# A change to a kernel

A Trainium2 kernel in Tile. Each change is traced through the code before it is run; then its result is given, and at the end why.

## The inputs

From the reference program:

~~~python
D_MODEL = 1024
BATCH = 1
SEQ = 256
DEPTH = 1
ATTN_HEADS = 8
ATTN_WIDTH = D_MODEL // 2
ATTN_HEAD_DIM = ATTN_WIDTH // ATTN_HEADS
MLSTM_HEADS = 4
MLSTM_WIDTH = D_MODEL - ATTN_WIDTH
MLSTM_HEAD_DIM = MLSTM_WIDTH // MLSTM_HEADS
IN_COLS = 3 * ATTN_WIDTH + 2 * MLSTM_WIDTH
CONV_WIDTH = 4
MLSTM_CHUNK = 64
MOBA_BLOCK = 256
MOBA_TOPK = 3
MOBA_QCHUNK = 32
D_FF = ((8 * D_MODEL // 3 + 127) // 128) * 128
N_MOD = 9
EPS = 1e-6
kernel_name = 'hymba_moba_mlstm_macaron_adaln'
_first_inputs = setup_inputs
_narrow_inputs = setup_inputs
~~~

The reference program's inputs, by name, type and shape:

~~~text
x: float32 [1, 256, 1024]
c: float32 [1, 1024]
w_ada: float32 [1, 1024, 9216]
b_ada: float32 [1, 9216]
ffn1_norm: float32 [1, 1024]
ffn1_w_gate: float32 [1, 1024, 2816]
ffn1_w_up: float32 [1, 1024, 2816]
ffn1_w_down: float32 [1, 2816, 1024]
mix_norm: float32 [1, 1024]
w_in: float32 [1, 1024, 2560]
conv_w: float32 [1, 4, 512]
conv_b: float32 [1, 512]
w_q_m: float32 [1, 4, 128, 128]
w_k_m: float32 [1, 4, 128, 128]
w_v_m: float32 [1, 4, 128, 128]
w_if: float32 [1, 1536, 8]
b_if: float32 [1, 8]
mlstm_norm: float32 [1, 512]
mlstm_skip: float32 [1, 512]
attn_norm: float32 [1, 512]
w_out: float32 [1, 1024, 1024]
ffn2_norm: float32 [1, 1024]
ffn2_w_gate: float32 [1, 1024, 2816]
ffn2_w_up: float32 [1, 1024, 2816]
ffn2_w_down: float32 [1, 2816, 1024]
final_norm: float32 [1024]
~~~

## The kernel

This version passes the check below.

~~~python
from contextlib import ExitStack
import numpy as np
import concourse.bass as bass
import concourse.tile as tile
from concourse import mybir
from concourse._compat import with_exitstack
from concourse.masks import make_identity
F32 = mybir.dt.float32
F32R = mybir.dt.float32r
BF16 = mybir.dt.bfloat16
AF = mybir.ActivationFunctionType
ALU = mybir.AluOpType
AX = mybir.AxisListType
P = 128
T = 256
D = 1024
ND = 8
NF = 22
W = T + 2
NH = 4
AH = 8
EPS = 1e-6
NEG = -1e30
C_BADA = 0
C_N1 = 72
C_N2 = 80
C_N3 = 88
C_NF = 96
C_CW = 104
C_CB = 120
C_MN = 124
C_SK = 128
C_AN = 132
C_BIF = 136
NSM = 137
TC = {"schedule_with_timeline_sim": True}
class Ordered:
    def __init__(self, tc, eng):
        self.tc, self.eng, self.on = tc, eng, False
    def __getattr__(self, name):
        f = getattr(self.eng, name)
        def call(*a, **k):
            r = f(*a, **k)
            return self.tc.keep_in_program_order(r) if self.on else r
        return call
@with_exitstack
def layer(ctx: ExitStack, tc: tile.TileContext, i, out: bass.AP):
    nc = tc.nc
    act, dve, pool, pe = (Ordered(tc, e) for e in (nc.scalar, nc.vector, nc.gpsimd, nc.tensor))
    sp = nc.sync
    def ordered(on):
        for e in (act, dve, pool, pe):
            e.on = on
    ordered(True)
    cst = ctx.enter_context(tc.tile_pool(name="cst", bufs=1))
    wp = ctx.enter_context(tc.tile_pool(name="wp", bufs=1))
    tmp = ctx.enter_context(tc.tile_pool(name="tmp", bufs=3))
    psp = ctx.enter_context(tc.tile_pool(name="psp", bufs=1, space=bass.MemoryType.PSUM))
    cnt = [0]
    def nm(s):
        cnt[0] += 1
        return f"{s}_{cnt[0]}"
    BANKS = {"b": 2, "m": 2, "a": 4}
    def bank(tag):
        return psp.tile([P, 512], F32, tag=tag, name=nm("ps" + tag), bufs=BANKS[tag])
    def t256(tag="t", dt=F32, bufs=2):
        return tmp.tile([P, T], dt, tag=tag, name=nm(tag), bufs=bufs)
    def as32(ap):
        return ap.bitcast(F32)
    def const(shape, dt, name):
        return cst.tile(shape, dt, tag=name, name=name)
    def dma(out, in_):
        return tc.keep_in_program_order(sp.dma_start(out, in_))
    def tables(name):
        tc.keep_in_program_order(act.preload_act_table_set(name))
    c_row = wp.tile([1, D], F32, tag="ada", name="c_row", bufs=3)
    x_sb = const([P, ND, T], F32, "x")
    sm = const([P, NSM], F32, "sm")
    dma(c_row, i["c"])
    dma(x_sb[:, 0:4], i["x"][:, 0:4])
    dma(x_sb[:, 4:8], i["x"][:, 4:8])
    dma(sm, i["small"])
    ones_m = const([P, P], F32, "ones_m")
    dve.memset(ones_m, 1.0 / D)
    eps_t = const([P, 1], F32, "eps")
    dve.memset(eps_t, EPS)
    tables("natural_log_exp_and_others")
    zeros = wp.tile([P, 512], F32, tag="prod", name="zeros", bufs=1)
    dve.memset(zeros, 0.0)
    ones_r = const([P, P], F32R, "ones_r")
    dve.tensor_scalar(ones_r, ones_m, float(D), None, ALU.mult)
    c_hl = wp.tile([P, D], F32R, tag="whi", name="c_hl", bufs=5)
    for k in range(2):
        dve.tensor_copy(c_hl[:, k * 512:(k + 1) * 512], zeros)
    c_bc = const([P, D], F32, "c_bc")
    sq = wp.tile([P, 2048], F32, tag="raw", name="sq", bufs=4).rearrange("p (d t) -> p d t", t=T)
    pw = bank("a")
    def warm(n):
        for _ in range(n):
            pe.matmul(pw[:, 0:P], ones_m, ones_m, start=True, stop=True)
    warm(9)
    act.activation(c_hl[0:1], c_row, AF.Copy)
    dve.tensor_tensor(c_hl[32:33], c_row, as32(c_hl[0:1]), ALU.subtract)
    pc = [bank("m") for _ in range(2)]
    for k in range(2):
        pe.matmul(pc[k], ones_r, c_hl[:, k * 512:(k + 1) * 512], start=True, stop=True)
    warm(2)
    act.activation(c_bc[:, 0:512], pc[0], AF.Copy)
    dve.tensor_tensor(sq[:, 0:4], x_sb[:, 0:4], x_sb[:, 0:4], ALU.mult)
    dve.tensor_tensor(sq[:, 0:2], sq[:, 0:2], sq[:, 2:4], ALU.add)
    act.activation(sq[:, 4:8], x_sb[:, 4:8], AF.Square)
    act.activation(c_bc[:, 512:1024], pc[1], AF.Copy)
    dve.tensor_tensor(sq[:, 4:6], sq[:, 4:6], sq[:, 6:8], ALU.add)
    ident = const([P, P], F32, "ident")
    make_identity(nc, ident)
    ident_b = const([P, P], BF16, "ident_b")
    make_identity(nc, ident_b)
    maskq = const([P, P], BF16, "maskq")
    pool.memset(maskq, 0.0)
    pool.affine_select(out=maskq, in_=maskq, compare_op=ALU.is_ge, fill=NEG, base=0,
                       pattern=[[-1, P]], channel_multiplier=1)
    maskt = const([P, T], F32, "maskt")
    pool.memset(maskt, 0.0)
    pool.affine_select(out=maskt, in_=maskt, compare_op=ALU.is_ge, fill=NEG, base=0,
                       pattern=[[1, T]], channel_multiplier=-1)
    ohc = const([P, NH, NH], F32, "ohc")
    pool.memset(ohc, 0.0)
    for h in range(NH):
        pool.memset(ohc[:, h, h:h + 1], 1.0)
    oh32 = const([36, NH, P], F32, "oh32")
    pool.memset(oh32, 0.0)
    for base in (0, 32):
        pool.affine_select(out=oh32, in_=oh32, compare_op=ALU.not_equal, fill=1.0, base=base,
                           pattern=[[1, NH], [0, P]], channel_multiplier=-1)
    ohr = const([36, NH, P], F32R, "ohr")
    dve.tensor_copy(ohr, oh32)
    SP = 1024
    chunks = [i["gu1"][n] for n in range(NF)]
    chunks += [i["dn1"][n] for n in range(11)]
    chunks += [i["wxm"][n] for n in range(2)]
    chunks += [i["wqk"][0], i["wqk"][1], i["wv"][0], i["wqk"][2], i["wqk"][3], i["wv"][1]]
    chunks += [i["wz"][n] for n in range(2)] + [i["wout"][n] for n in range(4)]
    chunks += [i["guA2"][n] for n in range(4)]
    chunks += [i["guB2"][n] for n in range(NF - 3)]
    chunks += [i["dn2"][n] for n in range(11)]
    raws, parts, used = [], [], [0]
    def raw_tile():
        return wp.tile([P, 2048], F32, tag="raw", name=nm("raw"), bufs=4)
    def load_to(n):
        while len(raws) <= min(n, len(chunks) - 1):
            src = chunks[len(raws)]
            n1 = src.shape[-1]
            raw = raw_tile()[:, 0:n1]
            cuts = 1 if len(raws) > 3 else 2
            for k in range(cuts):
                sl = slice(k * n1 // cuts, (k + 1) * n1 // cuts)
                dma(raw[:, sl], src[:, sl])
            raws.append(raw)
    def split_piece():
        if not parts or len(parts[-1]) * SP >= raws[len(parts) - 1].shape[-1]:
            parts.append([])
        raw, w = raws[len(parts) - 1], parts[-1]
        b = len(w) * SP
        m = min(SP, raw.shape[-1] - b)
        hi = wp.tile([P, SP], F32R, tag="whi", name=nm("whi"), bufs=5)
        lo = wp.tile([P, SP], F32R, tag="wlo", name=nm("wlo"), bufs=5)
        src = raw[:, b:b + m]
        act.activation(hi[:, 0:m], src, AF.Copy)
        dve.tensor_tensor(lo[:, 0:m], src, as32(hi[:, 0:m]), ALU.subtract)
        w.append((hi, lo))
    def split_to(n):
        n = min(n, len(chunks) - 1)
        while len(parts) <= n or len(parts[n]) * SP < raws[n].shape[-1]:
            split_piece()
    def weights(ahead=3):
        n = used[0]
        used[0] += 1
        load_to(n + ahead)
        split_to(n + 1)
        return parts[n]
    def part(w, b0, n):
        hi, lo = w[b0 // SP]
        b0 %= SP
        return hi[:, b0:b0 + n], lo[:, b0:b0 + n]
    def mm3(ps, w, b0, xh, xl, start, stop):
        hi, lo = part(w, b0, P)
        pe.matmul(ps, hi, xh, start=start, stop=False, skip_group_check=True)
        pe.matmul(ps, lo, xh, start=False, stop=False, skip_group_check=True)
        pe.matmul(ps, hi, xl, start=False, stop=stop, skip_group_check=True)
    mod = const([P, 72], F32, "mod")
    b1 = const([P, 72], F32, "b1")
    dve.tensor_scalar(b1, sm[:, 0:72], 1.0, None, ALU.add)
    gs = [const([P, ND], F32, f"gs{k}") for k in range(3)]
    sh = [const([P, ND], F32, f"sh{k}") for k in range(3)]
    gt = [const([P, ND], F32, f"gt{k}") for k in range(3)]
    NCOL = [C_N1, C_N2, C_N3]
    def ada(col, on_pool=False):
        t = wp.tile([P, D], F32, tag="ada", name=nm("ada"), bufs=3)
        dma(t, i["ada"][col])
        junk = wp.tile([P, D], BF16, tag="junk", name=nm("junk"), bufs=1)
        dve.scalar_tensor_tensor(junk, t, 1.0, c_bc, ALU.mult, ALU.mult,
                                 accum_out=mod[:, col:col + 1])
    def ada_gate_fin(k):
        s0 = 24 * k + 16
        dve.tensor_tensor(gt[k], mod[:, s0:s0 + 8], b1[:, s0:s0 + 8], ALU.add)
        if k != 1:
            dve.tensor_scalar(gt[k], gt[k], 0.5, None, ALU.mult)
    def scale_fin(k, a=0, b=ND, eng=dve):
        s0 = 24 * k + 8
        if b - a == 1:
            eng.tensor_scalar(gs[k][:, a:b], mod[:, s0 + a:s0 + b], b1[:, s0 + a:s0 + b],
                              sm[:, NCOL[k] + a:NCOL[k] + b], ALU.add, ALU.mult)
            return
        t = tmp.tile([P, ND], F32, tag="fin", name=nm("fin"), bufs=2)
        dve.tensor_tensor(t[:, a:b], mod[:, s0 + a:s0 + b], b1[:, s0 + a:s0 + b], ALU.add)
        dve.tensor_tensor(gs[k][:, a:b], t[:, a:b], sm[:, NCOL[k] + a:NCOL[k] + b], ALU.mult)
    def shift_fin(k, a=0, b=ND, eng=dve):
        s0 = 24 * k
        eng.tensor_tensor(sh[k][:, a:b], mod[:, s0 + a:s0 + b], sm[:, s0 + a:s0 + b], ALU.add)
    def ada_jobs(col, fin):
        r = [lambda on, c=c: ada(col + c, on) for c in range(8)]
        last = r[7]
        r[7] = lambda on: (last(on), fin())
        return r
    def scale_jobs(k):
        return ada_jobs(24 * k + 8, lambda: scale_fin(k))
    def shift_jobs(k):
        return ada_jobs(24 * k, lambda: shift_fin(k))
    def gate_jobs(k):
        return ada_jobs(24 * k + 16, lambda: ada_gate_fin(k))
    def newton(r0, v, shape, tag, eps=EPS):
        q = tmp.tile(shape, F32, tag="nw" + tag, name=nm("nw"), bufs=1)
        dve.scalar_tensor_tensor(q, r0, -0.5, r0, ALU.mult, ALU.mult)
        dve.scalar_tensor_tensor(q, v, eps, q, ALU.add, ALU.mult)
        dve.scalar_tensor_tensor(r0, q, 1.5, r0, ALU.add, ALU.mult)
    def rstd_of(parts, ones=None, tag="m", pre=True, mid=None):
        ps = bank(tag)[:, 0:T]
        for n, s in enumerate(parts):
            pe.matmul(ps, ones_m if ones is None else ones, s, start=(n == 0), stop=(n == len(parts) - 1))
        r = t256("rr", bufs=2)
        l = t256("rl", bufs=1)
        if pre:
            tables("natural_log_exp_and_others")
        act.activation(l, ps, AF.Ln, bias=eps_t)
        act.activation(r, l, AF.Exp, scale=-0.5)
        if mid:
            mid()
        newton(r, ps, [P, T], "x")
        return r
    hh = const([P, ND, W], F32R, "hh")
    hl = const([P, ND, W], F32R, "hl")
    def norm_whole(k, d, r):
        t = const([P, T], F32, "h_whole")
        dve.scalar_tensor_tensor(t, x_sb[:, d], gs[k][:, d:d + 1], r, ALU.mult, ALU.mult)
        act.activation(t, t, AF.Identity, bias=sh[k][:, d:d + 1])
        return t
    def norm_h(k, d, r):
        t = t256("ht", bufs=3)
        dve.scalar_tensor_tensor(t, x_sb[:, d], gs[k][:, d:d + 1], r, ALU.mult, ALU.mult)
        act.activation(hh[:, d, 0:T], t, AF.Identity, bias=sh[k][:, d:d + 1])
        dve.scalar_tensor_tensor(hl[:, d, 0:T], t, sh[k][:, d:d + 1], as32(hh[:, d, 0:T]), ALU.add, ALU.subtract)
    def pre_h(k, d):
        act.activation(hh[:, d, 0:T], x_sb[:, d], AF.Copy, scale=gs[k][:, d:d + 1])
        dve.scalar_tensor_tensor(hl[:, d, 0:T], x_sb[:, d], gs[k][:, d:d + 1], as32(hh[:, d, 0:T]),
                                 ALU.mult, ALU.subtract)
    def pre_shift(k):
        for c in range(2):
            act.activation(hh[:, :, T + c], sh[k], AF.Copy)
            dve.tensor_tensor(hl[:, :, T + c], sh[k], as32(hh[:, :, T + c]), ALU.subtract)
    def hilo(hi, lo, src):
        act.activation(hi, src, AF.Copy)
        dve.tensor_tensor(lo, src, as32(hi), ALU.subtract)
    acc = const([P, T], F32, "acc")
    def add_sq(d, eng):
        s = t256("sq", bufs=3)
        act.activation(s, x_sb[:, d], AF.Square)
        if d == 0:
            eng.tensor_copy(acc, s)
        elif d < ND - 1:
            eng.tensor_tensor(acc, acc, s, ALU.add)
        return s
    def residual(d, ps, g, k):
        dve.scalar_tensor_tensor(x_sb[:, d], ps, g[:, d:d + 1], x_sb[:, d], ALU.mult, ALU.add)
        if k is None:
            s = add_sq(d, pool)
            pool.tensor_scalar(fin_u[0][:, d], x_sb[:, d], sm[:, C_NF + d:C_NF + d + 1], None, ALU.mult)
            return s
        if d == ND - 1:
            s = add_sq(d, pool)
            pre_h(k, d)
        else:
            pre_h(k, d)
            s = add_sq(d, pool)
        return s
    fin_u = [None]
    def finish(gh, gl, ft, g, u):
        s = t256("sl")
        act.activation(s, g, AF.Silu)
        m = t256("gm")
        dve.tensor_tensor(m, s, u, ALU.mult)
        hilo(gh[:, ft], gl[:, ft], m)
    def finish_pre(gh, gl, ft, g, u, r):
        c = tmp.tile([P, 1], F32, tag="col", name=nm("col"), bufs=3)
        act.activation(c, g[:, T:T + 1], AF.Copy)
        t = t256("ht", bufs=3)
        dve.tensor_tensor(t, r, g[:, 0:T], ALU.mult)
        s = t256("sl")
        act.activation(s, t, AF.Silu, bias=c)
        t2 = t256("ht", bufs=3)
        dve.tensor_tensor(t2, r, u[:, 0:T], ALU.mult)
        m = t256("gm")
        dve.scalar_tensor_tensor(m, t2, u[:, T:T + 1], s, ALU.add, ALU.mult)
        hilo(gh[:, ft], gl[:, ft], m)
    ring = ["b", "m", "a", "a", "b", "m", "a", "a"]
    def ffn(k, nxt):
        nfa = 3
        with tc.tile_pool(name=f"g{k}", bufs=1) as gp:
            g2 = gp.tile([P, NF, 2, T], F32R, name=f"g2{k}")
            gh, gl = g2[:, :, 0], g2[:, :, 1]
            if k == 0:
                half = gp.tile([P, 8, 2 * T], F32, name="half")
                def adas(d):
                    ada(d, d > 0)
                    ada(8 + d)
                def fins(d):
                    scale_fin(0, d, d + 1)
                    shift_fin(0, d, d + 1)
                    norm_h(0, d, r1)
                def first(w, ps, x):
                    for ft in range(8):
                        for g in range(2):
                            pe.matmul(ps[ft][:, g * T:(g + 1) * T], w[:, (ft * 2 + g) * P:(ft * 2 + g + 1) * P], x,
                                      start=(g == 0), stop=False, skip_group_check=True)
                def outer(w, ps, d, stop, done=None):
                    for ft in range(8):
                        for g in range(2):
                            mm3(ps[ft][:, g * T:(g + 1) * T], w, (ft * 2 + g) * P, hh[:, d, 0:T], hl[:, d, 0:T],
                                start=False, stop=stop)
                        if done:
                            done(ft)
                def inner(w, f2, pb, d0, stop):
                    for d in range(4):
                        for g in range(2):
                            mm3(pb[:, g * T:(g + 1) * T], w, ((f2 * 4 + d) * 2 + g) * P, hh[:, d0 + d, 0:T],
                                hl[:, d0 + d, 0:T], start=(d == 0 and g == 0), stop=(stop and d == 3))
                def keep(ft):
                    if ft % 2:
                        act.activation(half[:, ft], ps[ft], AF.Copy)
                    else:
                        dve.tensor_copy(half[:, ft], ps[ft])
                ps = [bank(t) for t in ring]
                r1 = rstd_of([sq[:, d] for d in (0, 1, 4, 5)], pre=False,
                             mid=lambda: (warm(16), ada(8), ada(0), load_to(0), scale_fin(0, 0, 1, pool),
                                         shift_fin(0, 0, 1, pool)))
                h0 = norm_whole(0, 0, r1)
                parts.append([raws[0][:, k * SP:(k + 1) * SP] for k in range(2)])
                used[0] += 1
                for d in range(4):
                    ordered(d == 0)
                    if d < 3:
                        adas(d + 1)
                        load_to(d + 1)
                        fins(d + 1)
                        split_to(d + 1)
                        w = parts[d]
                        used[0] += d > 0
                    else:
                        w = weights()
                    if d == 0:
                        first(raws[0], ps, h0)
                    else:
                        outer(w, ps, d, False, keep if d == 3 else None)
                    if d == 1:
                        hilo(hh[:, 0, 0:T], hl[:, 0, 0:T], h0)
                ps = [bank(t) for t in ring]
                for j in range(4):
                    w = weights()
                    adas(4 + j)
                    fins(4 + j)
                    for f2 in range(2):
                        inner(w, f2, ps[2 * j + f2], 0, False)
                for d in range(4, 8):
                    w = weights()
                    if d > 5:
                        side(1, 0)
                    outer(w, ps, d, d == 7)
                late = [lambda ft=ft, pb=pb: finish(gh, gl, 8 + ft, pb[:, 0:T], pb[:, T:2 * T])
                        for ft, pb in enumerate(ps)]
                for j in range(4):
                    late.pop(0)()
                    late.pop(0)()
                    w = weights()
                    side(1, 1)
                    for f2 in range(2):
                        ft = 2 * j + f2
                        pb = bank(ring[ft])
                        inner(w, f2, pb, 4, True)
                        o = half[:, ft]
                        dve.tensor_tensor(o, o, pb, ALU.add)
                        finish(gh, gl, ft, o[:, 0:T], o[:, T:2 * T])
                late = []
                nfa = 16
            else:
                ps = [bank(t) for t in ("b", "b", "a", "a", "a", "a")]
                for d in range(ND):
                    if d % 2 == 0:
                        w = weights()
                    for n in range(6):
                        mm3(ps[n][:, 0:W], w, (d % 2 * 6 + n) * P, hh[:, d], hl[:, d],
                            start=(d == 0), stop=(d == ND - 1))
                    if d == 3:
                        r = rstd_of([acc, nxt_sq[0]])
                late = [lambda ft=ft: finish_pre(gh, gl, ft, ps[2 * ft], ps[2 * ft + 1], r) for ft in range(3)]
            for ft in range(nfa, NF):
                if late:
                    late.pop(0)()
                w = weights()
                if late:
                    late.pop(0)()
                side(*QF[k])
                if k == 0:
                    pb = bank(ring[ft % 8])
                    for d in range(ND):
                        for g in range(2):
                            mm3(pb[:, g * T:(g + 1) * T], w, (d * 2 + g) * P, hh[:, d, 0:T], hl[:, d, 0:T],
                                start=(d == 0 and g == 0), stop=(d == ND - 1))
                    finish(gh, gl, ft, pb[:, 0:T], pb[:, T:2 * T])
                else:
                    pb = [bank("maba"[ft % 4 - 3]) for g in range(2)]
                    for g in range(2):
                        for d in range(ND):
                            mm3(pb[g][:, 0:W], w, (g * ND + d) * P, hh[:, d], hl[:, d],
                                start=(d == 0), stop=(d == ND - 1))
                    finish_pre(gh, gl, ft, pb[0], pb[1], r)
            tables("natural_log_exp_and_others")
            w, rest = None, []
            for d in range(ND):
                pd = bank(ring[d % 8])
                for ft in range(NF):
                    b = d * NF + ft
                    if b % 16 == 0:
                        w = weights()
                        side(*QD[k][b // 16 % 2])
                    hi, lo = part(w, (b % 16) * P, P)
                    pe.matmul(pd, hi, g2[:, ft], start=(ft == 0), stop=(ft == NF - 1), skip_group_check=True)
                    rest.append(lambda lo=lo, ft=ft, pd=pd: pe.matmul(
                        pd[:, 0:T], lo, gh[:, ft], start=False, stop=(ft == NF - 1), skip_group_check=True))
                    while rest and (ft < NF - 4 or ft == NF - 1):
                        rest.pop(0)()
                dve.scalar_tensor_tensor(x_sb[:, d], pd[:, T:2 * T], gt[k][:, d:d + 1], x_sb[:, d], ALU.mult, ALU.add)
                nxt_sq[0] = residual(d, pd[:, 0:T], gt[k], nxt)
                if d == 6 and nxt is not None:
                    pre_shift(nxt)
    nxt_sq = [None]
    QF, QD, jobs = ((1,), (), (0,)), (((1,), (1, 0)), ((), ()), ((), ())), []
    def side(*on):
        for o in on:
            if jobs:
                jobs.pop(0)(o)
    jobs += scale_jobs(1) + gate_jobs(0) + shift_jobs(1) + gate_jobs(1) + scale_jobs(2) + shift_jobs(2)
    ffn(0, 1)
    px = [bank("a") for _ in range(4)]
    for c in range(2):
        w = weights()
        side(1)
        for d4 in range(4):
            d = c * 4 + d4
            for h in range(NH):
                mm3(px[h][:, 0:W], w, d4 * 512 + h * P, hh[:, d], hl[:, d], start=(d == 0), stop=(d == 7))
            if d == 0:
                r = rstd_of([acc, nxt_sq[0]], pre=False)
    with tc.tile_pool(name="mix", bufs=1) as mp:
        mixer(tc, nc, i, mp, locals())
    with tc.tile_pool(name="fin", bufs=1) as fp:
        u = fin_u[0] = fp.tile([P, ND, T], F32, name="u_out")
        jobs += gate_jobs(2)
        ffn(2, None)
        r = rstd_of([acc, nxt_sq[0]], pre=False)
        r2 = r.unsqueeze(1).to_broadcast([P, 2, T])
        for d in range(0, ND, 2):
            dve.tensor_tensor(u[:, d:d + 2], u[:, d:d + 2], r2, ALU.mult)
            (sp, nc.scalar)[d // 2 % 2].dma_start(out[:, d:d + 2], u[:, d:d + 2])
def mixer(tc, nc, i, mp, L):
    act, dve, pool, pe, sp = L["act"], L["dve"], L["pool"], L["pe"], L["sp"]
    nm, bank, t256, as32, dma = L["nm"], L["bank"], L["t256"], L["as32"], L["dma"]
    weights, part, mm3, hilo = L["weights"], L["part"], L["mm3"], L["hilo"]
    sm, hh, hl, tmp, eps_t = L["sm"], L["hh"], L["hl"], L["tmp"], L["eps_t"]
    residual, newton, rstd_of, tables = L["residual"], L["newton"], L["rstd_of"], L["tables"]
    ident, ident_b, maskq, maskt, ohc, ohr = (L[k] for k in ("ident", "ident_b", "maskq", "maskt", "ohc", "ohr"))
    nxt_sq, r, px, acc2 = L["nxt_sq"], L["r"], L["px"], L["acc"]
    side, jobs = L["side"], L["jobs"]
    def mt(shape, name, dt=F32, tag=None, bufs=1):
        return mp.tile(shape, dt, name=nm(name), tag=tag or name, bufs=bufs)
    def tiles(*done):
        w = weights()
        for g in range(2):
            pb = bank("b")
            for d in range(8):
                mm3(pb[:, 0:W], w, (g * 8 + d) * P, hh[:, d], hl[:, d], start=(d == 0), stop=(d == 7))
            done[g](pb)
            yield
    def shifted(dst):
        def done(pb):
            col = tmp.tile([P, 1], F32, tag="col", name=nm("col"), bufs=3)
            act.activation(col, pb[:, T:T + 1], AF.Copy)
            t = t256("ht", bufs=3)
            dve.tensor_tensor(t, r, pb[:, 0:T], ALU.mult)
            act.activation(dst, t, AF.Identity, bias=col)
        return done
    ones_h = mt([P, P], "ones_h")
    pool.memset(ones_h, 2.0 / D)
    wTv = L["raw_tile"]()
    dma(wTv, i["wm"])
    wT = wTv[:, 0:1536].rearrange("p (n e) -> p n e", e=P)
    wv0 = wTv[:, 1536:2048].rearrange("p (n e) -> p n e", e=P)
    wif = tmp.tile([P, 12, 40], F32, tag="wif", name="wif", bufs=1)
    dma(wif, i["wif"])
    wfold = mt([P, 1344], "wfold", tag="cn")
    wg = wfold[:, 0:320].rearrange("p (n c) -> p n c", c=40)
    wqk = wfold[:, 320:832].rearrange("p (n c) -> p n c", c=P)
    wv = wfold[:, 832:1344].rearrange("p (n c) -> p n c", c=P)
    def fold():
        pg = bank("a")
        for h in range(NH):
            pe.matmul(pg[:, h * 40:(h + 1) * 40], wT[:, h], wif[:, h * 3], start=(h == 0), stop=False,
                      skip_group_check=True)
            pe.matmul(pg[:, h * 40:(h + 1) * 40], wT[:, 4 + h], wif[:, h * 3 + 1], start=False, stop=True,
                      skip_group_check=True)
            pe.matmul(pg[:, 160 + h * 40:160 + (h + 1) * 40], wT[:, 8 + h], wif[:, h * 3 + 2], start=False,
                      stop=True, skip_group_check=True)
        act.activation(wfold[:, 0:320], pg[:, 0:320], AF.Copy)
        pqk = bank("a")
        for h in range(NH):
            pe.matmul(pqk[:, h * P:(h + 1) * P], wT[:, h], wT[:, 4 + h], start=(h == 0), stop=(h == NH - 1),
                      skip_group_check=True)
        act.activation(wfold[:, 320:832], pqk, AF.Copy, scale=float(P) ** -0.5)
        vmean = mt([P, NH], "vmean")
        dve.tensor_reduce(vmean, wv0, AX.X, ALU.add)
        dve.tensor_scalar(vmean, vmean, 1.0 / P, None, ALU.mult)
        for h in range(NH):
            dve.tensor_scalar(wv[:, h], wv0[:, h], vmean[:, h:h + 1], None, ALU.subtract)
    xm = mt([P, NH, T + 3], "xm", tag="A")
    dve.memset(xm[:, :, 0:3], 0.0)
    xc = mt([P, NH, T], "xc")
    def conv(h):
        col = tmp.tile([P, 1], F32, tag="col", name=nm("col"), bufs=3)
        act.activation(col, px[h][:, T:T + 1], AF.Copy)
        t = t256("ht", bufs=3)
        dve.tensor_tensor(t, r, px[h][:, 0:T], ALU.mult)
        act.activation(xm[:, h, 3:T + 3], t, AF.Identity, bias=col)
        cv = t256("gm")
        cw = C_CW + h * 4
        pool.tensor_scalar(cv, xm[:, h, 0:T], sm[:, cw:cw + 1], sm[:, C_CB + h:C_CB + h + 1], ALU.mult, ALU.add)
        for k in range(1, 4):
            dve.scalar_tensor_tensor(cv, xm[:, h, k:k + T], sm[:, cw + k:cw + k + 1], cv, ALU.mult, ALU.add)
        act.activation(xc[:, h], cv, AF.Silu)
    vm = mt([P, 2, NH, P], "vm")
    def m_values():
        for s in range(2):
            pv = bank("m")
            for h in range(NH):
                pe.matmul(pv[:, h * P:(h + 1) * P], xm[:, h, 3 + s * P:3 + (s + 1) * P], wv[:, h],
                          start=(h == 0), stop=(h == NH - 1), skip_group_check=True)
            act.activation(vm[:, s], pv, AF.Copy)
    qk = mt([P, NH, T], "qk")
    def m_queries():
        for h2 in range(2):
            pq = bank("m")
            for h in (2 * h2, 2 * h2 + 1):
                pe.matmul(pq[:, h % 2 * T:(h % 2 + 1) * T], wqk[:, h], xc[:, h], start=(h % 2 == 0), stop=True,
                          skip_group_check=True)
            act.activation(qk[:, 2 * h2:2 * h2 + 2], pq, AF.Copy)
    rows = mt([36, T], "rows", F32R)
    dve.tensor_scalar(rows, maskt[0:36], 0.0, None, ALU.mult)
    def spread(src):
        act.activation(rows[0:4], src, AF.Copy)
        dve.tensor_tensor(rows[32:36], src, as32(rows[0:4]), ALU.subtract)
    st = {}
    lneps = mt([NH, 1], "lneps")
    pool.memset(lneps, float(np.log(EPS)))
    def gates():
        pgt = bank("m")
        for h in range(NH):
            pe.matmul(pgt[0:40, 0:T], wg[:, 4 + h], xm[:, h, 3:T + 3], start=(h == 0), stop=False,
                      skip_group_check=True)
            pe.matmul(pgt[0:40, 0:T], wg[:, h], xc[:, h], start=False, stop=(h == NH - 1), skip_group_check=True)
        bi, bf = sm[0:4, C_BIF:C_BIF + 1], sm[32:36, C_BIF:C_BIF + 1]
        ee = mt([NH, T], "ee", tag="R2")
        act.activation(ee, pgt[32:36, 0:T], AF.Abs, bias=bf)
        tables("natural_log_exp_and_others")
        act.activation(ee, ee, AF.Exp, scale=-1.0)
        gf = mt([NH, T], "gf", tag="R1")
        dve.tensor_scalar(gf, pgt[32:36, 0:T], bf, 0.0, ALU.add, ALU.min)
        lg = mt([NH, T], "lg", tag="R4")
        act.activation(lg, ee, AF.Ln, bias=1.0)
        u1 = mt([NH, T], "u1", tag="R3")
        dve.tensor_scalar(u1, ee, 1.0, -1.0, ALU.add, ALU.add)
        dve.tensor_tensor(u1, u1, ee, ALU.subtract)
        dve.tensor_tensor(gf, gf, u1, ALU.add)
        dve.tensor_tensor(gf, gf, lg, ALU.subtract)
        F = mt([NH, T], "F", tag="R2")
        dve.tensor_tensor_scan(F, gf, gf, 0.0, ALU.add, ALU.bypass)
        na = st["na"] = mt([NH, T], "na", tag="R3")
        dve.scalar_tensor_tensor(na, F, bi, pgt[0:4, 0:T], ALU.subtract, ALU.subtract)
        nM = mt([NH, T], "nM", tag="R4")
        dve.tensor_tensor_scan(nM, na, na, 0.0, ALU.min, ALU.bypass)
        spread(nM)
        em = st["em"] = mt([NH, T], "em", tag="R1")
        dve.tensor_tensor(em, nM, F, ALU.subtract)
        act.activation(em, em, AF.Exp, scale=2.0, bias=lneps)
        dve.tensor_scalar(em, em, 1e-30, 1e30, ALU.max, ALU.min)
    nac = mt([P, 8], "nac")
    wE = [mt([P, 384], f"wE{h}") for h in range(NH)]
    def decays():
        na = st["na"]
        pa = bank("m")
        for s in range(2):
            pe.matmul(pa[:, s * 4:s * 4 + 4], na[:, s * P:(s + 1) * P], ident[0:4, 0:4], start=(s == 0),
                      stop=(s == 1), skip_group_check=True)
        dve.tensor_copy(nac, pa[:, 0:8])
        for h2 in range(2):
            pM = bank("m")
            for h in (2 * h2, 2 * h2 + 1):
                pe.matmul(pM[:, h % 2 * T:(h % 2 + 1) * T], ohr[:, h], rows, start=(h % 2 == 0), stop=True,
                          skip_group_check=True)
            for h in (2 * h2, 2 * h2 + 1):
                for s in range(2):
                    n = T - s * P
                    dve.scalar_tensor_tensor(wE[h][:, s * T:s * T + n],
                                             pM[:, h % 2 * T + s * P:(h % 2 + 1) * T],
                                             nac[:, s * 4 + h:s * 4 + h + 1], maskt[:, 0:n], ALU.subtract, ALU.min)
                act.activation(wE[h], wE[h], AF.Exp)
    cn = mt([P, NH, T], "cn")
    def m_scores(h):
        pS = bank("m")
        pe.matmul(pS[:, 0:T], xc[:, h, 0:P], qk[:, h], start=True, stop=False, skip_group_check=True)
        pe.matmul(pS[:, T:384], xc[:, h, P:T], qk[:, h, P:T], start=False, stop=True, skip_group_check=True)
        dve.tensor_tensor(wE[h], wE[h], pS[:, 0:384], ALU.mult)
    def m_sums(h):
        if h == 0:
            st["prow"] = bank("a")
        prow = st["prow"]
        pn = bank("b" if h == 3 else "m")
        pe.matmul(pn[:, 0:T], vm[:, 0, h], wE[h][:, 0:T], start=True, stop=False, skip_group_check=True)
        pe.matmul(pn[:, P:T], vm[:, 1, h], wE[h][:, T:384], start=False, stop=True, skip_group_check=True)
        pe.matmul(prow[0:4, 0:T], ohc[:, h], wE[h][:, 0:T], start=(h == 0), stop=False, skip_group_check=True)
        pe.matmul(prow[0:4, P:T], ohc[:, h], wE[h][:, T:384], start=False, stop=(h == NH - 1),
                  skip_group_check=True)
        act.activation(cn[:, h], pn[:, 0:T], AF.Copy)
        s = st["sq", h] = t256("sq", bufs=3)
        act.activation(s, cn[:, h], AF.Square)
    def m_vars(h):
        pe.matmul(st["prow"][0:4, T:2 * T], ohc[:, h], st["sq", h], start=False, stop=(h == NH - 1),
                  skip_group_check=True)
    def m_factors():
        prow, em = st["prow"], st["em"]
        act.on = dve.on = True
        dd = mt([NH, T], "dd", tag="R2")
        act.activation(dd, prow[0:4, 0:T], AF.Square, scale=EPS ** 0.5)
        dve.tensor_tensor(dd, dd, em, ALU.max)
        vv = mt([NH, T], "vv", tag="R3")
        dve.scalar_tensor_tensor(vv, prow[0:4, T:2 * T], 1.0 / P, dd, ALU.mult, ALU.add)
        rs = mt([NH, T], "rs", tag="R1")
        act.activation(rs, vv, AF.Ln)
        act.activation(rs, rs, AF.Exp, scale=-0.5)
        newton(rs, vv, [NH, T], "r", 0.0)
        spread(rs)
        act.on = dve.on = False
    mix0 = [mt([P, T], name, F32R) for name in ("mix0h", "mix0l")]
    def mix(k):
        return mix0 if k == 0 else (hh[:, k, 0:T], hl[:, k, 0:T])
    zs = mt([P, NH, T], "zs")
    def z_silu(h2):
        z2 = zs[:, 2 * h2:2 * h2 + 2]
        tc.keep_in_program_order(act.activation(z2, z2, AF.Silu))
    def m_out_pre(h):
        dve.scalar_tensor_tensor(cn[:, h], cn[:, h], sm[:, C_MN + h:C_MN + h + 1], zs[:, h], ALU.mult, ALU.mult)
        dve.scalar_tensor_tensor(xc[:, h], xc[:, h], sm[:, C_SK + h:C_SK + h + 1], zs[:, h], ALU.mult, ALU.mult)
    def m_spread():
        st["pb"] = [bank("b") for _ in range(2)]
        for h in range(NH):
            pe.matmul(st["pb"][h // 2][:, h % 2 * T:(h % 2 + 1) * T], ohr[:, h], rows, start=(h % 2 == 0), stop=True,
                      skip_group_check=True)
    def m_out(h):
        t1 = t256("ht", bufs=3)
        dve.tensor_tensor(t1, cn[:, h], st["pb"][h // 2][:, h % 2 * T:(h % 2 + 1) * T], ALU.mult)
        dve.tensor_tensor(t1, t1, xc[:, h], ALU.add)
        hilo(*mix(4 + h), t1)
    sc = 64 ** -0.5
    va = mt([P, 2, 512], "va")
    oa = mt([P, 4, T + 3], "oa", tag="A")
    def queries(j):
        qa, ka = st["qk", j] = mt([P, T], "qa", bufs=2), mt([P, T], "ka", bufs=2)
        return tiles(shifted(qa), shifted(ka))
    def scores(j):
        qa, ka = st["qk", j]
        ps = [bank("a"), bank("a")]
        for e in range(2):
            rw = slice(e * 64, e * 64 + 64)
            pe.matmul(ps[e][:, 0:P], qa[rw, 0:P], ka[rw, 0:P], start=True, stop=False,
                      skip_group_check=True)
            pe.matmul(ps[e][:, P:384], qa[rw, P:T], ka[rw], start=False, stop=False,
                      skip_group_check=True)
        for e in range(2):
            pe.matmul(ps[e][:, 0:P], ident_b, maskq, start=False, stop=True, skip_group_check=True)
            pe.matmul(ps[e][:, T:384], ident_b, maskq, start=False, stop=True, skip_group_check=True)
        mx = tmp.tile([P, 4], F32, tag="mx", name=nm("mx"), bufs=2)
        for e in range(2):
            dve.tensor_reduce(mx[:, e:e + 1], ps[e][:, 0:P], AX.X, ALU.max, negate=True)
            dve.tensor_reduce(mx[:, 2 + e:3 + e], ps[e][:, P:384], AX.X, ALU.max, negate=True)
        dve.tensor_scalar(mx, mx, sc, None, ALU.mult)
        pr = st["pr", j] = mt([P, 2, 384], "pr", bufs=2)
        su = tmp.tile([P, 4], F32, tag="su", name=nm("su"), bufs=2)
        ri = tmp.tile([P, 4], F32, tag="ri", name=nm("ri"), bufs=2)
        for e in range(2):
            act.activation(pr[:, e, 0:P], ps[e][:, 0:P], AF.Exp, bias=mx[:, e:e + 1], scale=sc,
                           accum_out=su[:, e:e + 1])
            act.activation(pr[:, e, P:384], ps[e][:, P:384], AF.Exp, bias=mx[:, 2 + e:3 + e], scale=sc,
                           accum_out=su[:, 2 + e:3 + e])
        dve.reciprocal(ri, su)
        for e in range(2):
            dve.tensor_scalar(pr[:, e, 0:P], pr[:, e, 0:P], ri[:, e:e + 1], None, ALU.mult)
            dve.tensor_scalar(pr[:, e, P:384], pr[:, e, P:384], ri[:, 2 + e:3 + e], None, ALU.mult)
    def values(c):
        v = [t256("gm"), t256("gm")]
        yield from tiles(shifted(v[0]), shifted(v[1]))
        pt = bank("a")
        for s in range(2):
            for g in range(2):
                pe.transpose(pt[:, (s * 2 + g) * P:(s * 2 + g + 1) * P], v[g][:, s * P:(s + 1) * P], ident)
        act.activation(va[:, :, c * T:(c + 1) * T], pt.rearrange("p (s c) -> p s c", s=2), AF.Copy)
        yield
    def turn(j):
        for e in range(2):
            pt = bank("a")
            for b in range(3):
                pe.transpose(pt[:, b * P:(b + 1) * P], st["pr", j][:, e, b * P:(b + 1) * P], ident)
            pT = st["pT", j, e] = mt([P, 384], "pT", tag=f"pT{e}", bufs=2)
            act.activation(pT, pt[:, 0:384], AF.Copy)
    def weigh(j):
        po = bank("a")
        for e in range(2):
            pT = st["pT", j, e]
            rw = slice(e * 64, e * 64 + 64)
            vs = slice(j * P + e * 64, j * P + e * 64 + 64)
            pe.matmul(po[rw, 0:T], va[:, 0, vs], pT[:, 0:T], start=True, stop=False, skip_group_check=True)
            pe.matmul(po[rw, P:T], va[:, 1, vs], pT[:, T:384], start=False, stop=True, skip_group_check=True)
        act.activation(oa[:, j, 0:T], po[:, 0:T], AF.Copy)
        s = st["osq"] = t256("sq", bufs=3)
        act.activation(s, oa[:, j, 0:T], AF.Square)
        if j == 0:
            pool.tensor_copy(acc2, s)
        elif j < 3:
            pool.tensor_tensor(acc2, acc2, s, ALU.add)
    def a_out():
        r2 = rstd_of([acc2, st["osq"]], ones_h, "a", pre=False)
        for j in range(4):
            o = oa[:, j, 0:T]
            dve.scalar_tensor_tensor(o, o, sm[:, C_AN + j:C_AN + j + 1], r2, ALU.mult, ALU.mult)
            if j == 0:
                hilo(*mix(0), o)
    side(1, 0)
    g = queries(0)
    conv(0)
    next(g)
    conv(1)
    next(g)
    fold()
    side(1, 0)
    g = queries(1)
    conv(2)
    next(g)
    conv(3)
    next(g)
    g0 = values(0)
    side(0, 1)
    next(g0)
    gates()
    next(g0)
    scores(0)
    m_queries()
    g = queries(2)
    side(0, 1)
    next(g)
    next(g0)
    m_values()
    decays()
    next(g)
    scores(1)
    turn(0)
    g = queries(3)
    side(0, 1)
    next(g)
    weigh(0)
    m_scores(0)
    m_scores(1)
    next(g)
    turn(1)
    scores(2)
    m_scores(2)
    g0 = values(1)
    side(0, 1)
    next(g0)
    weigh(1)
    scores(3)
    m_sums(0)
    next(g0)
    turn(2)
    m_scores(3)
    m_sums(1)
    g = tiles(shifted(zs[:, 0]), shifted(zs[:, 1]))
    side(1)
    next(g)
    next(g0)
    turn(3)
    weigh(2)
    for e in (pe, act, dve):
        e.on = True
    weigh(3)
    m_sums(2)
    m_vars(0)
    a_out()
    next(g)
    act.on = dve.on = False
    m_sums(3)
    m_vars(1)
    m_vars(2)
    g = tiles(shifted(zs[:, 2]), shifted(zs[:, 3]))
    side(1)
    next(g)
    m_vars(3)
    m_factors()
    z_silu(0)
    next(g)
    z_silu(1)
    for h in range(NH):
        m_out_pre(h)
    for j in range(1, 4):
        hilo(*mix(j), oa[:, j, 0:T])
    po = [bank(t) for t in ("m", "m", "a", "a")]
    for c in range(4):
        w = weights()
        pe.on = c < 2
        for k2 in range(2):
            k = c * 2 + k2
            for d in range(8):
                mm3(po[d // 2][:, (d % 2) * T:(d % 2 + 1) * T], w, (k2 * 8 + d) * P, *mix(k),
                    start=(c == 0 and k2 == 0 and d % 2 == 0), stop=(c == 3 and k2 == 1))
                if (k, d) == (2, 7):
                    m_spread()
                    for h in range(NH):
                        m_out(h)
    side(*[0] * len(jobs))
    L["pre_shift"](2)
    for d in range(8):
        nxt_sq[0] = residual(d, po[d // 2][:, (d % 2) * T:(d % 2 + 1) * T], L["gt"][1], 2)
def _pack(a):
    f = np.float32
    def c(x):
        return np.ascontiguousarray(x)
    def cols(v):
        return v.reshape(-1, P).T
    r = {}
    r["x"] = c(a["x"][0].T.reshape(ND, P, T).transpose(1, 0, 2))
    r["c"] = c(a["c"].reshape(1, D))
    r["ada"] = c(a["w_ada"][0].T.reshape(72, P, D))
    sm = np.zeros((P, NSM), f)
    sm[:, 0:72] = cols(a["b_ada"][0])
    sm[:, C_N1:C_N1 + 8] = cols(a["ffn1_norm"][0])
    sm[:, C_N2:C_N2 + 8] = cols(a["mix_norm"][0])
    sm[:, C_N3:C_N3 + 8] = cols(a["ffn2_norm"][0])
    sm[:, C_NF:C_NF + 8] = cols(a["final_norm"])
    sm[:, C_CW:C_CW + 16] = a["conv_w"][0].reshape(4, NH, P).transpose(2, 1, 0).reshape(P, 16)
    sm[:, C_CB:C_CB + 4] = cols(a["conv_b"][0])
    sm[:, C_MN:C_MN + 4] = cols(a["mlstm_norm"][0])
    sm[:, C_SK:C_SK + 4] = cols(a["mlstm_skip"][0])
    sm[:, C_AN:C_AN + 4] = cols(a["attn_norm"][0])
    sm[0:4, C_BIF] = a["b_if"][0][0:4]
    sm[32:36, C_BIF] = a["b_if"][0][4:8]
    r["small"] = sm
    for n, k in (("1", "ffn1"), ("2", "ffn2")):
        gu = np.stack([a[f"{k}_w_gate"][0], a[f"{k}_w_up"][0]])
        gu = gu.reshape(2, ND, P, NF, P).transpose(2, 1, 3, 0, 4)
        whole = gu.transpose(2, 0, 1, 3, 4).reshape(NF, P, 2048)
        if n == "1":
            def outer(d, f):
                return [gu[:, k, f:f + 8].reshape(P, 2048) for k in range(d, d + 4)]
            def inner(d, f):
                return [gu[:, d:d + 4, k:k + 2].transpose(0, 2, 1, 3, 4).reshape(P, 2048) for k in range(f, f + 8, 2)]
            r["gu1"] = c(np.stack(outer(0, 0) + inner(0, 8) + outer(4, 8) + inner(4, 0) + list(whole[16:])))
        else:
            r["guA2"] = c(gu[:, :, 0:3].reshape(P, 4, 2, 768).transpose(1, 0, 2, 3).reshape(4, P, 1536))
            r["guB2"] = c(whole.reshape(NF, P, ND, 2, P)[3:].transpose(0, 1, 3, 2, 4).reshape(NF - 3, P, 2048))
        dn = a[f"{k}_w_down"][0].reshape(NF, P, ND, P).transpose(2, 0, 1, 3)
        r["dn" + n] = c(dn.reshape(11, 16, P, P).transpose(0, 2, 1, 3).reshape(11, P, 2048))
    wi = a["w_in"][0].reshape(ND, P, 20, P)
    def kouter(w):
        return c(w.reshape(2, 4, P, 512).transpose(0, 2, 1, 3).reshape(2, P, 2048))
    def columns(*tiles):
        return [wi[:, :, [k, l]].transpose(1, 2, 0, 3).reshape(P, 2048) for k, l in tiles]
    r["wqk"] = c(np.stack(columns((0, 4), (1, 5), (2, 6), (3, 7))))
    r["wv"] = c(np.stack(columns((8, 9), (10, 11))))
    r["wxm"] = kouter(wi[:, :, 12:16])
    r["wz"] = c(np.stack(columns((16, 17), (18, 19))))
    r["wout"] = c(a["w_out"][0].reshape(4, 2, P, D).transpose(0, 2, 1, 3).reshape(4, P, 2048))
    q, k, v = a["w_q_m"][0], a["w_k_m"][0], a["w_v_m"][0]
    wm = np.concatenate([q.transpose(0, 2, 1), k.transpose(0, 2, 1), v.transpose(0, 2, 1)])
    r["wm"] = c(np.concatenate([wm, v]).transpose(1, 0, 2).reshape(P, 2048))
    wif = np.zeros((P, 12, 40), f)
    w = a["w_if"][0].reshape(12, P, 8).transpose(1, 0, 2)
    wif[:, :, 0:4] = w[:, :, 0:4]
    wif[:, :, 32:36] = w[:, :, 4:8]
    r["wif"] = wif
    return r
def kernel(**inputs):
    import concourse.bacc as bacc
    from concourse.bass_utils import run_bass_kernel_spmd
    arrays = _pack({k: np.asarray(v) for k, v in inputs.items()})
    nc = bacc.Bacc("TRN2", target_bir_lowering=False, num_devices=1)
    ins = {k: nc.dram_tensor("in_" + k, v.shape, mybir.dt.from_np(v.dtype), kind="ExternalInput").ap()
           for k, v in arrays.items()}
    out = nc.dram_tensor("out", (P, ND, T), F32, kind="ExternalOutput").ap()
    with tile.TileContext(nc, **TC) as tc:
        layer(tc, ins, out)
    r = run_bass_kernel_spmd(nc, [{"in_" + k: v for k, v in arrays.items()}], core_ids=[0])
    o = r.results[0]["out"]
    return np.ascontiguousarray(o.transpose(2, 1, 0).reshape(1, T, D))
~~~

## The check

Each version is built for the chip and then run in the instruction-level simulator with its race detector on. The run must end, and the outputs must be finite and agree with the reference within bounds. A version can fail by a data race, a semaphore race, a deadlock, NaN or inf, wrong values, a read of memory that it has not written, or a refusal by the build. The simulator fills memory that was never written with NaN and refuses most reads of bytes that still belong to an earlier tile. Tile gives a tile its slot at its first write; tiles of one tag take their slots in the order in which the code first writes them, while other ready work may be reordered; a deadlock over slots is found when the kernel is built.

## Change 1, to the kernel above

~~~diff
--- before.py
+++ after.py
@@ -17,6 +17,7 @@
 ND = 8
 NF = 22
 W = T + 2
+WS = T + 16
 NH = 4
 AH = 8
 EPS = 1e-6
@@ -105,11 +106,13 @@
     for k in range(2):
         pe.matmul(pc[k], ones_r, c_hl[:, k * 512:(k + 1) * 512], start=True, stop=True)
     warm(2)
-    act.activation(c_bc[:, 0:512], pc[0], AF.Copy)
+    for k in range(2):
+        act.activation(c_bc[:, k * 512:(k + 1) * 512], pc[k], AF.Copy)
     dve.tensor_tensor(sq[:, 0:4], x_sb[:, 0:4], x_sb[:, 0:4], ALU.mult)
     dve.tensor_tensor(sq[:, 0:2], sq[:, 0:2], sq[:, 2:4], ALU.add)
     act.activation(sq[:, 4:8], x_sb[:, 4:8], AF.Square)
-    act.activation(c_bc[:, 512:1024], pc[1], AF.Copy)
+    b1 = const([P, 72], F32, "b1")
+    dve.tensor_scalar(b1, sm[:, 0:72], 1.0, None, ALU.add)
     dve.tensor_tensor(sq[:, 4:6], sq[:, 4:6], sq[:, 6:8], ALU.add)
     ident = const([P, P], F32, "ident")
     make_identity(nc, ident)
@@ -133,7 +136,6 @@
         pool.affine_select(out=oh32, in_=oh32, compare_op=ALU.not_equal, fill=1.0, base=base,
                            pattern=[[1, NH], [0, P]], channel_multiplier=-1)
     ohr = const([36, NH, P], F32R, "ohr")
-    dve.tensor_copy(ohr, oh32)
     SP = 1024
     chunks = [i["gu1"][n] for n in range(NF)]
     chunks += [i["dn1"][n] for n in range(11)]
@@ -188,8 +190,6 @@
         pe.matmul(ps, lo, xh, start=False, stop=False, skip_group_check=True)
         pe.matmul(ps, hi, xl, start=False, stop=stop, skip_group_check=True)
     mod = const([P, 72], F32, "mod")
-    b1 = const([P, 72], F32, "b1")
-    dve.tensor_scalar(b1, sm[:, 0:72], 1.0, None, ALU.add)
     gs = [const([P, ND], F32, f"gs{k}") for k in range(3)]
     sh = [const([P, ND], F32, f"sh{k}") for k in range(3)]
     gt = [const([P, ND], F32, f"gt{k}") for k in range(3)]
@@ -247,8 +247,8 @@
             mid()
         newton(r, ps, [P, T], "x")
         return r
-    hh = const([P, ND, W], F32R, "hh")
-    hl = const([P, ND, W], F32R, "hl")
+    hh = const([P, ND, WS], F32R, "hh")[:, :, 0:W]
+    hl = const([P, ND, WS], F32R, "hl")[:, :, 0:W]
     def norm_whole(k, d, r):
         t = const([P, T], F32, "h_whole")
         dve.scalar_tensor_tensor(t, x_sb[:, d], gs[k][:, d:d + 1], r, ALU.mult, ALU.mult)
@@ -356,7 +356,7 @@
                 parts.append([raws[0][:, k * SP:(k + 1) * SP] for k in range(2)])
                 used[0] += 1
                 for d in range(4):
-                    ordered(d == 0)
+                    ordered(d < 3)
                     if d < 3:
                         adas(d + 1)
                         load_to(d + 1)
@@ -372,6 +372,7 @@
                         outer(w, ps, d, False, keep if d == 3 else None)
                     if d == 1:
                         hilo(hh[:, 0, 0:T], hl[:, 0, 0:T], h0)
+                        act.activation(ohr, oh32, AF.Copy)
                 ps = [bank(t) for t in ring]
                 for j in range(4):
                     w = weights()
@@ -381,24 +382,22 @@
                         inner(w, f2, ps[2 * j + f2], 0, False)
                 for d in range(4, 8):
                     w = weights()
-                    if d > 5:
-                        side(1, 0)
+                    side(1)
                     outer(w, ps, d, d == 7)
-                late = [lambda ft=ft, pb=pb: finish(gh, gl, 8 + ft, pb[:, 0:T], pb[:, T:2 * T])
-                        for ft, pb in enumerate(ps)]
+                late = [lambda ft=ft: finish(gh, gl, 8 + ft, ps[ft][:, 0:T], ps[ft][:, T:2 * T])
+                        for ft in (2, 3, 6, 7, 0, 1, 4, 5)]
                 for j in range(4):
-                    late.pop(0)()
-                    late.pop(0)()
+                    if j < 2:
+                        late.pop(0)()
+                        late.pop(0)()
                     w = weights()
-                    side(1, 1)
                     for f2 in range(2):
                         ft = 2 * j + f2
-                        pb = bank(ring[ft])
+                        pb = bank("a")
                         inner(w, f2, pb, 4, True)
                         o = half[:, ft]
                         dve.tensor_tensor(o, o, pb, ALU.add)
                         finish(gh, gl, ft, o[:, 0:T], o[:, T:2 * T])
-                late = []
                 nfa = 16
             else:
                 ps = [bank(t) for t in ("b", "b", "a", "a", "a", "a")]
@@ -417,9 +416,10 @@
                 w = weights()
                 if late:
                     late.pop(0)()
-                side(*QF[k])
+                if k or ft > 17:
+                    side(*QF[k])
                 if k == 0:
-                    pb = bank(ring[ft % 8])
+                    pb = bank("aaaabm"[ft - 16])
                     for d in range(ND):
                         for g in range(2):
                             mm3(pb[:, g * T:(g + 1) * T], w, (d * 2 + g) * P, hh[:, d, 0:T], hl[:, d, 0:T],
@@ -441,13 +441,18 @@
                     if b % 16 == 0:
                         w = weights()
                         side(*QD[k][b // 16 % 2])
+                    if nxt is None and d == ND - 1:
+                        mm3(pd[:, 0:T], w, (b % 16) * P, gh[:, ft], gl[:, ft], start=(ft == 0), stop=(ft == NF - 1))
+                        continue
                     hi, lo = part(w, (b % 16) * P, P)
                     pe.matmul(pd, hi, g2[:, ft], start=(ft == 0), stop=(ft == NF - 1), skip_group_check=True)
                     rest.append(lambda lo=lo, ft=ft, pd=pd: pe.matmul(
                         pd[:, 0:T], lo, gh[:, ft], start=False, stop=(ft == NF - 1), skip_group_check=True))
                     while rest and (ft < NF - 4 or ft == NF - 1):
                         rest.pop(0)()
-                dve.scalar_tensor_tensor(x_sb[:, d], pd[:, T:2 * T], gt[k][:, d:d + 1], x_sb[:, d], ALU.mult, ALU.add)
+                if nxt is not None or d < ND - 1:
+                    dve.scalar_tensor_tensor(x_sb[:, d], pd[:, T:2 * T], gt[k][:, d:d + 1], x_sb[:, d], ALU.mult,
+                                             ALU.add)
                 nxt_sq[0] = residual(d, pd[:, 0:T], gt[k], nxt)
                 if d == 6 and nxt is not None:
                     pre_shift(nxt)
@@ -457,12 +462,12 @@
         for o in on:
             if jobs:
                 jobs.pop(0)(o)
-    jobs += scale_jobs(1) + gate_jobs(0) + shift_jobs(1) + gate_jobs(1) + scale_jobs(2) + shift_jobs(2)
+    jobs += gate_jobs(0) + scale_jobs(1) + shift_jobs(1) + gate_jobs(1) + scale_jobs(2) + shift_jobs(2)
     ffn(0, 1)
     px = [bank("a") for _ in range(4)]
     for c in range(2):
         w = weights()
-        side(1)
+        side(1, 0)
         for d4 in range(4):
             d = c * 4 + d4
             for h in range(NH):
@@ -477,9 +482,9 @@
         ffn(2, None)
         r = rstd_of([acc, nxt_sq[0]], pre=False)
         r2 = r.unsqueeze(1).to_broadcast([P, 2, T])
-        for d in range(0, ND, 2):
-            dve.tensor_tensor(u[:, d:d + 2], u[:, d:d + 2], r2, ALU.mult)
-            (sp, nc.scalar)[d // 2 % 2].dma_start(out[:, d:d + 2], u[:, d:d + 2])
+        for n, (a, b) in enumerate(((0, 2), (2, 4), (4, 6), (6, 7), (7, 8))):
+            dve.tensor_tensor(u[:, a:b], u[:, a:b], r2[:, 0:b - a], ALU.mult)
+            (sp, nc.scalar)[n % 2].dma_start(out[:, a:b], u[:, a:b])
 def mixer(tc, nc, i, mp, L):
     act, dve, pool, pe, sp = L["act"], L["dve"], L["pool"], L["pe"], L["sp"]
     nm, bank, t256, as32, dma = L["nm"], L["bank"], L["t256"], L["as32"], L["dma"]
@@ -809,7 +814,7 @@
     m_scores(3)
     m_sums(1)
     g = tiles(shifted(zs[:, 0]), shifted(zs[:, 1]))
-    side(1)
+    side(1, 0, 0)
     next(g)
     next(g0)
     turn(3)
@@ -840,6 +845,7 @@
     po = [bank(t) for t in ("m", "m", "a", "a")]
     for c in range(4):
         w = weights()
+        side(0)
         pe.on = c < 2
         for k2 in range(2):
             k = c * 2 + k2
~~~

### Trace

1. Hunks, in order.
- `WS = T + 16` is a new constant (272).
- The two `c_bc` copies become a loop over `k`; `b1` and its DVE add move up beside the `sq` work.
- The DVE copy into `ohr` goes, and so does the old `b1` site.
- `hh` and `hl` are allocated at `WS` columns and sliced back to `W`.
- `ordered(d == 0)` becomes `ordered(d < 3)`.
- `act.activation(ohr, oh32, AF.Copy)` is added at `d == 1`.
- In `ffn(0)`, `side(1, 0)` for `d > 5` becomes `side(1)` for d = 4..7.
- `late` is reordered, only four entries are popped in the `j` loop, `side(1, 1)` is removed there, and the banks become tag `a`.
- In the `ft` loop `side` is called only if `k or ft > 17`, and banks come from `"aaaabm"`.
- The last `d` of the last down projection uses `mm3` into `pd[:, 0:T]`.
- `jobs` starts with `gate_jobs(0)` instead of `scale_jobs(1)`.
- `side(1, 0)` in the `px` loop, the output split in five, `side(1, 0, 0)` and `side(0)` in the mixer.

2. `c_bc` and `b1`. Both halves of `c_bc` are still written from `pc[0]` and `pc[1]` before `ada(8)` reads them. `b1` reads `sm[:, 0:72]`, whose `dma(sm, i["small"])` is already written above, and `const` is defined before it. The operands are SBUF fp32 on DVE.

3. `ohr`. Is it written before its first reader? The first reader is `pe.matmul(pM..., ohr[:, h], rows, ...)` in `decays`, in the mixer. The new ACT write at `d == 1` of `ffn(0)` comes long before, and `oh32` is filled by Pool before it. ACT reads and writes SBUF, so the operand is legal.

4. `hh`/`hl`. Row pitch goes from 258 to 272 floats: 8 * 14 * 4 = 448 bytes more per partition each, 896 in all. Indices such as `hh[:, :, T + c]` with c up to 1 reach column 257, inside the slice of 258. Growth is small.

5. `ordered(d < 3)`. Could the forced order meet a slot that is freed later? At d = 2, `split_to(3)` writes `whi` pieces that need slots held by `parts[1]`; its readers, `outer` at d = 1, stand earlier in the code. `c_hl` held the other `whi` slot and was read by the `pc` matmuls. Every freeing read stands before the write in program order.

6. Banks in the `j` loop. `ring` gives tag `a` to ft 2, 3, 6, 7. At j = 0 `late` finishes 2 and 3, freeing two `a` slots for two `bank("a")`; at j = 1 it finishes 6 and 7, freeing the other two. At j = 2 and 3 the `pb` tiles of j = 0 and 1 have been read by the `half` add. Entries 0, 1, 4, 5 are left and keep tags b, m, b, m.

7. `ft` loop. ft = 16 pops entries 0 and 1, ft = 17 pops 4 and 5. Then ft = 16..19 use `a`, ft = 20 `b`, ft = 21 `m`; both `b` and both `m` holders are done by then. The lambda now reads `ps` late, but `ps` is not reassigned in this branch afterwards. `gh` rows: 8..15 from `late`, 0..7 from `j`, 16..21 here, so all 22 are covered.

8. Job count. `side` pops one job per argument. New order: `gate_jobs(0)` is jobs 1..8, `scale_jobs(1)` 9..16, `shift_jobs(1)` 17..24. In `ada_jobs` only `r[7]` calls `fin()`, so `gs[1]` is written wholly at job 16 and `sh[1]` at job 24.

Pops before the down projection: d = 4..7 give 4. The `j` loop gives 0. `QF[0]` is `(1,)`, so ft = 18, 19, 20, 21 give 4. The total is 8, which completes `gt[0]`.

For comparison, the old version had 4 + 8 + 6 = 18 here, with scale first, so `gs[1]` was complete.

9. Down projection with k = 0, nxt = 1. `side(*QD[k][b // 16 % 2])` with `QD[0] = ((1,), (1, 0))`, which the diff leaves alone: an even chunk pops one, an odd chunk two.
- d = 0 covers b = 0..21: b = 0 pops job 9, b = 16 pops 10 and 11.
- Then `residual(0, pd[:, 0:T], gt[k], nxt)` runs `pre_h(1, 0)`: `act.activation(hh[:, d, 0:T], x_sb[:, d], AF.Copy, scale=gs[k][:, d:d + 1])`, with `gs[1][:, 0:1]`.

Has anything else written `gs[1]`? `fins` calls `scale_fin(0, ...)` only, and `const` allocates without a memset. So the question closes with no writer at all: `scale_fin(1)` is still five jobs away.

10. Following it on: b = 32 gives 12, b = 48 gives 14, b = 64 gives 15, b = 80 gives 17. Chunk b = 80 lies in d = 3 (66..87). Thus `pre_h(1, d)` for d = 0, 1, 2 all read `gs[1]` before its write. Tile tracks dependencies in the order the accesses are traced, so the later write cannot be put ahead of these reads; it would only wait for them.

11. The same count for the shift: after d = 6 (b up to 153), chunks b = 0..144 are ten, popping 5 + 10 = 15, total 23. `pre_shift(1)` then reads `sh[1]`, which job 24 would write. That pops at b = 160, in d = 7. This is a second unwritten read.

12. Remaining places. The final `mm3` accumulates hi*gh, lo*gh, hi*gl into `pd[:, 0:T]` and the `pd[:, T:2 * T]` add is skipped for that `d`; `rest` was emptied at ft = 21 of d = 6. The output pieces (0,2), (2,4), (4,6), (6,7), (7,8) cover 8 rows. The extra mixer `side` calls only draw jobs sooner, and `side(*[0] * len(jobs))` still flushes the rest.

13. Weighing: the banks, order and output changes hold. The reordered `jobs` with fewer pops leaves `gs[1]` unwritten at its first read in `residual(0, ...)`, on every schedule, and `sh[1]` likewise at `pre_shift(1)`. The forecast is a read of memory never written, met first at `gs[1]`.

Verdict before the run: it reads memory that it has not written, or goes out of bounds (chance of passing: 3 in 100).

### Result

The version read memory that it had not written, or went out of bounds.

~~~text
RuntimeError: Attempt to read data for sbuf tensor sh1_154 (id: 29) accessed memory that's uninitialized
~~~

## Trying a fix

Step 11 found this fault: the message's `sh1_154` (id 29) is `sh[1]`, read by `pre_shift(1)` at 23 jobs, one short of 24. Step 9's `gs[1]` shortage has the same root; both need more pops before the down projection, 16 instead of 8.

~~~diff
--- before.py
+++ after.py
@@ -383,5 +383,5 @@
                 for d in range(4, 8):
                     w = weights()
-                    side(1)
+                    side(1, 0)
                     outer(w, ps, d, d == 7)
                 late = [lambda ft=ft: finish(gh, gl, 8 + ft, ps[ft][:, 0:T], ps[ft][:, T:2 * T])
@@ -458,5 +458,5 @@
                     pre_shift(nxt)
     nxt_sq = [None]
-    QF, QD, jobs = ((1,), (), (0,)), (((1,), (1, 0)), ((), ()), ((), ())), []
+    QF, QD, jobs = ((1, 0), (), (0,)), (((1,), (1, 0)), ((), ()), ((), ())), []
     def side(*on):
         for o in on:
~~~

Two pops at each of d = 4..7 and ft = 18..21 make 16, so `gt[0]` and `gs[1]` are written before the down projection. Its first ten chunks pop 15 more, passing job 24 before `pre_shift(1)`. No tile is added; the `ada` ring keeps 3 slots. The remaining risk is a fault in the bank order or the forced order that the early stop hid; it weighs little. Chance of passing: 88 in 100.

The patched version passed the check.

The run confirms that both reads now find written tiles; the patched version was not run on a chip. The patch cures the fault. It gives up most of the thinning before the down projection: 16 jobs precede it, against 8 in change 1 and 18 before the change. The first try's "16 instead of 8" overstates the need: 13 beforehand suffice for `gs[1]`, 9 for `sh[1]`. Extra pops in `QD[0]` could serve too. Neither hunk ran alone.

## Why change 1 failed

The rule, from the code and the message: for ACT and DVE reads such as these, a tile must be written in program order before its first read. Before the change, scale came first in `jobs` and 18 jobs were popped before the down projection, so `gs[1]` was already complete and job 24 came at b = 48.

A chip would be harmed too: by the code, it would take stale SBUF bytes as shift and scale. That was not run.

The trace in hindsight. The forecast of an unwritten read was right. Step 11 decided it: its job count recounts correctly and names the tile in the message.

Step 13 is false in "met first at `gs[1]`": the message names `sh1`. Likely, `pre_shift` was moved ahead: `ordered(False)` holds from d = 3, and its read of `sh[1]` waits for no writer, whereas `pre_h` waits for the residual's `x_sb[:, d]`. The run does not show whether this is so.

The `gs[1]` fault of steps 9 and 10 stands in the code. The patched version does not have it. The message comes from the run, after a build that would have found a deadlock over slots, and the patched version passes with the lines of steps 5 to 7 unchanged, which bears out their bank and slot checks.

To carry over. When a change reorders a queue of deferred jobs or removes calls that draw from it, count the jobs drawn before each first read of what a job writes, for every tile the queue fills.
